# A change to a kernel

A Trainium2 kernel in raw Bass. Each change is traced through the code before it is run; then its result is given, and at the end why.

## The inputs

From the reference program:

~~~python
D_MODEL = 1024
BATCH = 1
SEQ = 256
DEPTH = 2
F32 = jnp.float32
PLE_DIM = 256
EPS = 1e-6
NEG = -1e30
TINY = 1e-30
SSD_W = D_MODEL
SSD_HEAD_DIM = 64
SSD_H = SSD_W // SSD_HEAD_DIM
SSD_G = 2
SSD_HG = SSD_H // SSD_G
SSD_N = 128
SSD_CONV = 5
SSD_XBC = SSD_W + 2 * SSD_G * SSD_N
SSD_CHUNK = 64
HG_W = D_MODEL
HG_HEAD_DIM = 128
HG_H = HG_W // HG_HEAD_DIM
HG_CHUNK = 16
ML_W = D_MODEL
ML_HEAD_DIM = 128
ML_H = ML_W // ML_HEAD_DIM
ML_CHUNK = 64
N_BRANCH = 3
D_FF = 2816
FFN_CONV = 3
IN_SIZES = (SSD_W, SSD_XBC, 2 * SSD_H,
            HG_W, 2 * HG_W, HG_W, HG_W,
            ML_W, ML_W, ML_W, 2 * ML_H, 2 * ML_H, ML_W,
            N_BRANCH * D_MODEL)
N_IN = sum(IN_SIZES)
DEPTH_2 = 1
MIX_WIDTH = D_MODEL
ATTN_WIDTH = MIX_WIDTH // 2
POOL_WIDTH = MIX_WIDTH - ATTN_WIDTH
N_DIFF_HEADS = 4
DIFF_HEAD_DIM = ATTN_WIDTH // (2 * N_DIFF_HEADS)
DIFF_VALUE_DIM = 2 * DIFF_HEAD_DIM
ROT_DIM = DIFF_HEAD_DIM // 4
ROPE_THETA = 500000.0
Q_BLOCK = 128
TOP_K_IN_GROUP = 2
def setup_inputs(seed=0):
    out = dict(first_inputs(seed))
    for name, value in second_inputs(seed + 1).items():
        if name != "x":
            out[name + "_2"] = value
    return out
def setup_inputs(seed=0):
    import zlib
    import numpy as np
    out = dict(_drawn_inputs(seed))
    spreads = {}
    factors = {'ssd_d': 6.849,
     'ssd_norm_g': 3.826,
     'hg_lb_raw': 5.278,
     'hg_norm_g': 6.539,
     'ml_i_bias': 8.0,
     'ml_norm_g': 7.413,
     'norm_ffn_g': 2.998,
     'ffn_conv_b': 3.005,
     'norm1_g_2': 8.0,
     'lambda_q1_2': 8.0,
     'lambda_k1_2': 8.0,
     'lambda_q2_2': 3.501,
     'lambda_k2_2': 8.0,
     'subln_g_2': 8.0,
     'pool_scale_2': 4.29,
     'norm2_g_2': 6.824,
     'b_router_group_2': 8.0,
     'b_router_expert_2': 8.0,
     'final_g_2': 2.957}
    for name, (base, spread) in spreads.items():
        noise = np.random.default_rng([zlib.crc32(name.encode()), seed]).standard_normal(out[name].shape)
        drawn = base * np.exp(spread * noise) if base else spread * noise
        out[name] = jnp.asarray(drawn.astype(out[name].dtype))
    for name, factor in factors.items():
        out[name] = (out[name] * factor).astype(out[name].dtype)
    return out
~~~

## The kernel

This version passes the check below. Parts that the changes do not touch are left out, as marked.

~~~python
from contextlib import ExitStack
import numpy as np
import concourse.bass as bass
from concourse import mybir
F32 = mybir.dt.float32
U32 = mybir.dt.uint32
F32R = mybir.dt.float32r
I32 = mybir.dt.int32
ONE_BITS = 0x3F800000
ALU = mybir.AluOpType
ACT = mybir.ActivationFunctionType
AX_X = mybir.AxisListType.X
P = 128
D = 1024
S = 256
KC = D // P
T = S // P
DEPTH = 2
# ... lines 19 to 33 left out
GBANKS = 3
# ... lines 35 to 42 left out
UNITS = len(KINDS)
# ... lines 44 to 61 left out
    use, out = 0, {}
# ... lines 63 to 78 left out
USE, USES = bank_uses()
# ... lines 80 to 104 left out
GROUPS, PER_GROUP = 4, 8
EXPERTS = GROUPS * PER_GROUP
# ... lines 107 to 113 left out
ROUTER = WOUT2 + 4
MOE = ROUTER + 1
# ... lines 116 to 124 left out
SLOTS = 32
# ... lines 126 to 167 left out
    one, zero = np.ones((P, P), np.float32), np.zeros((P, P), np.float32)
# ... lines 169 to 182 left out
    def __init__(self, sem, per_layer, credit=0):
        self.sem, self.per, self.credit = sem, per_layer, credit
    def at(self, lay, n):
        return lay * self.per + (self.credit + n)
class Steps:
    def __init__(self, eng, sem):
        self.eng, self.sem, self.n = eng, sem, 0
    def done(self, ins):
        ins.then_inc(self.sem, 1)
        self.n += 1
    def wait(self, back=0):
        self.eng.wait_ge(self.sem, self.n - back)
def program(nc, stream, par_d, con_d, x_d, par2_d, con2_d, out, upto=None):
    ctx = ExitStack()
    with ctx:
        def sb(name, shape, dt=F32):
            return ctx.enter_context(nc.sbuf_tensor(name, shape, dt))
        def sem(name):
            return ctx.enter_context(nc.semaphore(name))
        with nc.sbuf_tensor("ring", [P, RING, UNIT], F32) as ring, nc.sbuf_tensor("arena", [P, 130, S], F32) as arena:
            pass
        ring_r = sb("ring_r", [P, RING, UNIT], F32R)
        as_r, at = {}, 0
# ... lines 206 to 211 left out
        with nc.sbuf_tensor("u", [P, KC, S], F32) as u:
# ... lines 213 to 215 left out
        with nc.sbuf_tensor("place_of_parameters", [P, UNIT], F32) as par_place:
# ... lines 217 to 219 left out
        with nc.sbuf_tensor("place_of_rows", [P, UNIT], F32) as rows_place:
# ... lines 221 to 231 left out
        rstd = sb("rstd", [P, 2, 2, S])
        small = sb("small", [P, 256])
        rowt = sb("rowt", [EXPERTS, S])
        mod = sb("mod", [P, 80])
        eps = sb("eps", [P, 1])
        path = sb("path", [P, 1])
        def chunks(at, n):
            return arena[:, at:at + n, :]
# ... lines 240 to 244 left out
        def flat(at, n):
            return arena[:, at:at + n, :].rearrange("p c s -> p (c s)")
# ... lines 247 to 255 left out
        HID, FT, PLE, PLG = 8, (98, 100), 42, 50
# ... lines 257 to 263 left out
        PADA, PADB, EA, WA, WAT, RD = 28, 33, (38, 42), (46, 48), (50, 52), 54
        HIDE, UAGAIN, ROW = (0, 4), 8, 128
# ... lines 266 to 278 stand in the diff
        mtmp = arena[0:8, XTOK:XTOK + 6, :].rearrange("p (i d) s -> p i d s", d=2)
        rtmp = arena[0:96, XTOK + 6:XTOK + 8, :]
# ... lines 281 to 292 left out
        def high_at(n):
# ... lines 294 to 299 left out
            i -= len(SCAN)
# ... lines 301 to 306 stand in the diff
            return chunks_r(at, 16).rearrange("p (d h) s -> p d (h s)", d=2)[:, :, 0:4 * S]
        def scan_u(k, n):
# ... lines 309 to 323 left out
        def p2(name, i=0, n=1):
            at = PAR2[name]
            return flat(PAR2_AT, 3)[:, at + i:at + i + n]
# ... lines 327 to 329 left out
        par_in, con_in, stored = sem("par_landed"), sem("ones_landed"), sem("stored")
# ... lines 331 to 334 left out
        unit_done = signal("unit_done", UNITS)
        freed = [signal(f"bank{i}_read", USES_PER_BANK) for i in range(GBANKS)]
        center = signal("center_taps_done", 6 + 22)
        sq_ready = signal("squares_ready", 8)
        ss_ready = signal("square_sums_ready", 2)
        rs_ready = signal("rstd_ready", 2)
        u_ready = signal("u_ready", 16)
        ur_ready = signal("u_scaled_by_rstd", 4)
# ... lines 343 to 420 left out
        h_new = signal("h_sums_ready", 4)
# ... lines 422 to 425 left out
        rope_mm, rope_ok = sem("rope_turned"), sem("rope_done")
# ... lines 427 to 433 stand in the diff
        wb_mm, wb_free = sem("expert_row_spread"), sem("expert_up_read")
        e4_freed = sem("expert_bank3_read")
        gate_ok, hide_ok, y2_fin = sem("expert_gate"), sem("expert_hidden"), sem("x_final")
        utT, utT_cp = sem("u_transposed"), sem("u_by_token_copied")
# ... lines 438 to 442 left out
        ye_cp, wn_cp, s_sum = sem("slot_outputs_copied"), sem("slot_weights_copied"), sem("slots_summed")
        B2 = DEPTH * UNITS
        def done2(m):
            return unit_done.sem, B2 + m + 1
# ... lines 447 to 611 left out
        for at, n in enumerate(tail):
# ... lines 613 to 626 left out
        n_layers = DEPTH if second else 1
# ... lines 628 to 630 left out
        in_order = [m for k, n in sched for m in
                    ([n] if k in ("unit", "products") else [ADA1 + 2 * n, ADA1 + 2 * n + 1] if k == "ada" else [])]
# ... lines 633 to 643 stand in the diff
        @block.sync
        def _(sp):
            total = n_units if upto and not second else B2 + MOE
            sp.dma_start(con[:, 0:2 * P], con_d[:, 0:2 * P]).then_inc(con_in, 16)
            for n in range(RING):
                if n == 0:
                    sp.wait_ge(x_in[1], 16)
                part = KC * 96 if n == 0 else UNIT
                sp.dma_start(ring[:, n, 0:part], stream[n][:, 0:part]).then_inc(landed[n], 16)
            sp.dma_start(con[:, 2 * P:NKEPT], con_d[:, 2 * P:NKEPT]).then_inc(con_rest, 16)
            sp.dma_start(con_layers[:], con_d[:, NKEPT:NCON]).then_inc(con_rest, 16)
            looped = min(total, B2) // RING
            with sp.Fori(1, looped) as i:
                for r in range(RING):
                    sp.wait_ge(unit_done.sem, i * RING + (r - RING + 1))
                    sp.dma_start(ring[:, r, :], stream[i * RING + r]).then_inc(landed[r], 16)
# ... lines 660 to 678 left out
            if second:
# ... lines 680 to 688 left out
                sp.wait_ge(*done2(ROUTER))
                expert_unit(18)
                sp.wait_ge(utT, 4)
                expert_unit(19)
                for n in range(PLACES, 2 * PLACES):
                    sp.wait_ge(*done2(MOE + n - PLACES))
                    sp.dma_start(e_slot(n), stream[B2 + MOE + n]).then_inc(e_sem(n), 16)
                again = PLACES + E_ONCE
                rounds, rest = divmod(EXPERTS * 6 - 2 * PLACES, ERING)
                with sp.Fori(1, rounds + 1) as i:
                    for r in range(ERING):
                        sp.wait_ge(unit_done.sem, i * ERING + (B2 + MOE + again + r - ERING + 1))
                        sp.dma_start(e_slot(again + r), stream[i * ERING + (B2 + MOE + again + r)]).then_inc(e_landed[r], 16)
                for r in range(rest):
                    n = again + (rounds + 1) * ERING + r
# ... lines 704 to 712 stand in the diff
            pool.dma_start(mod[:, 64:72], par2_d[:, PAR2["c"]:PAR2["c"] + 8]).then_inc(par2_in, 16)
            for lay in range(n_layers):
# ... lines 715 to 724 left out
                for k in range(SSD_H):
                    if k >= 4:
                        pool.wait_ge(arg_ok.sem, arg_ok.at(lay, k - 3))
                    pool.dma_start(flat(SPREAD[k % 4], 2), rows_d[k:k + 1].broadcast_to([P, 2 * S])).then_inc(bc_in[k % 4], 16)
# ... lines 729 to 740 left out
        def _(pe):
# ... lines 742 to 747 left out
            def unit(lay, n):
# ... lines 749 to 771 left out
                bank = G[use % GBANKS]
# ... lines 773 to 1076 left out
            def norm2(n, pieces=range(4)):
                for j in pieces:
                    norm_sum(DEPTH, 4 * (n - 1), j)
# ... lines 1080 to 1244 left out
            for i in range(T):
                o = A[0][:, i * 64:i * 64 + 36]
                for k in range(KC):
                    if i == 0:
                        pe.wait_ge(u_ready.sem, u_ready.at(DEPTH, 2 * KC + k + 1))
                    for g in QUARTERS:
                        pe.matmul(o[g:g + 32], u[:, k, i * P + g:i * P + g + 32], w[:, k, 0:36], start=(k == 0), stop=False,
                                  skip_group_check=True)
                mm = pe.matmul(o, con[0:1, CON["ones"]:CON["ones"] + P], p2("b_route", 0, 36)[0:1], start=False, stop=True,
                               skip_group_check=True)
            mm.then_inc(unit_done.sem, 1)
            for q in range(4):
# ... lines 1257 to 1262 stand in the diff
                for j in range(T):
                    for g in QUARTERS:
                        pe.matmul(A[0][g:g + 32, 256 + 32 * i:288 + 32 * i], cn("fw", j * S + i * P + g, j * S + i * P + g + 32),
                                  member[:, j], start=(j == 0), stop=(j == T - 1), skip_group_check=True)
            for j in range(T):
                for g in QUARTERS:
# ... lines 1269 to 1287 stand in the diff
                    mm = pe.transpose(A[1][0:32, i * P:(i + 1) * P], small[:, 128 + 32 * i:160 + 32 * i], ident)
                mm.then_inc(r_T, 1)
# ... lines 1290 to 1295 left out
                with pe.Fori(0, (EXPERTS - 6) // 2) as i:
                    for a in range(2):
# ... lines 1298 to 1303 stand in the diff
                    pe.wait_ge(x_cp, q)
                for c in range(KC):
                    for i in range(T):
                        for g in QUARTERS:
                            mm = pe.matmul(G[1][g:g + 32, c * 2 * SLOTS:(c + 1) * 2 * SLOTS],
                                           utok[:, i, c * P + g:c * P + g + 32], pick2[:, i, :],
                                           start=(i == 0), stop=(i == T - 1), skip_group_check=True)
                mm.then_inc(x_mm, 1)
            def slot_gate_up(i, c):
# ... lines 1313 to 1318 left out
                for j in range(4):
# ... lines 1320 to 1322 left out
                    for k in range(2):
                        for g in QUARTERS:
                            mm = pe.matmul(G[0][g:g + 32, 0:S], xe[:, 2 * j + k, a * SLOTS:(a + 1) * SLOTS],
                                           w[:, k, g * 8:g * 8 + S], start=(j == k == 0), stop=(j == 3 and k == 1),
                                           skip_group_check=True)
# ... lines 1328 to 1343 left out
            def slot_down(i, c):
                r = i * 2
                pe.wait_ge(ht_cp, r + (c + 1))
                if c or not isinstance(r, int):
                    pe.wait_ge(ye_cp, r + c)
                for j in range(2):
# ... lines 1350 to 1352 left out
                    for k in range(2):
                        for g in QUARTERS:
                            mm = pe.matmul(G[2][g:g + 32, 0:S], hte[:, k, j, :],
                                           w[:, k, g * 8:g * 8 + S], start=(j == k == 0), stop=(j == 1 and k == 1),
                                           skip_group_check=True)
                    mm.then_inc(unit_done.sem, 1)
            def slot_sum(i, c):
# ... lines 1360 to 1371 stand in the diff
                pick_tokens(picks)
                slot_turn(i, c)
                slot_sum(i, c - 1)
                slot_down(i, c)
                slot_gate_up(i, c + 2)
                slot_turn(i, c + 1)
# ... lines 1378 to 1384 stand in the diff
                slot_turn(0, 0)
                pick_tokens(1)
# ... lines 1387 to 1392 stand in the diff
                with pe.Fori(0, PAIRS - 3) as i:
                    slot_pair(i, 4, i + 3)
                slot_gate_up(0, EXPERTS - 1)
                slot_turn(0, EXPERTS - 2)
                slot_sum(0, EXPERTS - 3)
                slot_down(0, EXPERTS - 2)
                slot_turn(0, EXPERTS - 1)
# ... lines 1400 to 1402 left out
            def moe_units(first, e_gate, e_down, start):
# ... lines 1404 to 1410 left out
                for j in range(4) if e_gate is not None else ():
# ... lines 1412 to 1414 left out
                    for b in range(4):
                        for c in range(2):
                            for k in range(2):
                                mm = pe.matmul(E4[b][:, c * S:(c + 1) * S], w[:, k, c * 512 + b * P:c * 512 + (b + 1) * P],
                                               arena[:, UAGAIN + 2 * j + k, :], start=(j == c == k == 0), stop=(j == 3 and k == 1),
                                               skip_group_check=True)
# ... lines 1421 to 1426 left out
                for j in range(2):
# ... lines 1428 to 1430 left out
                    for ch in range(KC):
                        for k in range(2):
                            mm = pe.matmul(A[ch // 2][:, ch % 2 * S:ch % 2 * S + S], w[:, k, ch * P:(ch + 1) * P],
                                           arena[:, HIDE[par_e] + 2 * j + k, :],
                                           start=(start and ch % 2 == 0 and j == k == 0),
                                           stop=False, skip_group_check=True)
                    mm.then_inc(unit_done.sem, 1)
                    n += 1
            pe.wait_ge(path_ok, 1)
            some_over = pe.value_load(path[0:1, 0:1].bitcast(I32), min_val=0, max_val=ONE_BITS)
            with pe.If(some_over == 0):
# ... lines 1442 to 1448 stand in the diff
            def unit(lay, n):
# ... lines 1450 to 1453 left out
                act.wait_ge(unit_done.sem, unit_done.at(lay, POS[n] + 1))
                if kind == "hi":
                    for i in range(T):
                        use = USE[n - 1 + i]
                        act.activation(hvtok[:, i, j // 2 * 512:j // 2 * 512 + 512], G[use % GBANKS][:, :], ACT.Copy)\
                            .then_inc(freed[use % GBANKS].sem, 1)
# ... lines 1460 to 1472 left out
                bank, f = G[USE[n] % GBANKS], freed[USE[n] % GBANKS]
                if kind == "rows":
                    act.activation(rows[:, :], bank[0:96, 0:S], ACT.Identity, bias=pc("row_b")[0:96]).then_inc(f.sem, 1)
                elif kind in ("xbc", "up"):
# ... lines 1477 to 1479 left out
                    for c in range(2):
# ... lines 1481 to 1484 left out
                        a = act.activation(arena[:, dst, :], bank[:, c * S:(c + 1) * S], ACT.Identity,
                                           scale=pc(wn, ch * width + width // 2), bias=pc(bn, ch))
# ... lines 1487 to 1498 left out
            def prime():
                act.preload_act_table_set("natural_log_exp_and_others")
# ... lines 1501 to 1512 left out
            def item(kind, k, lay):
# ... lines 1514 to 1600 left out
                elif kind == "ssd_log":
                    act.wait_ge(yss.sem, yss.at(lay, 1))
                    act.activation(rstd[:, 0].rearrange("p a s -> p (a s)"), A[0][:, :], ACT.Ln, scale=2.0 / D,
                                   bias=eps[:, 0:1]).then_inc(yln.sem, 1)
                elif kind == "ssd_root":
                    act.wait_ge(yln.sem, yln.at(lay, 1))
                    act.activation(rstd[:, 1].rearrange("p a s -> p (a s)"), rstd[:, 0].rearrange("p a s -> p (a s)"), ACT.Exp,
                                   scale=-0.5).then_inc(yrs.sem, 1)
# ... lines 1609 to 1656 left out
                elif kind in ("split", "hi"):
# ... lines 1658 to 1667 left out
                    elif k == OF["up"]:
                        act.wait_ge(unit_done.sem, unit_done.at(lay, POS[last("bh")] + 1))
                    act.activation(high(k), scan_high_or_low(k, ring[:, POS[k] % RING, :]), ACT.Copy).then_inc(whi_ok.sem, 1)
                elif kind == "u_high":
                    act.wait_ge(hqk.sem, hqk.at(lay, 9))
                    for j in range(4):
                        act.activation(scan_u(2 * j, 2).rearrange("p c s -> p (c s)"), u[:, 2 * j:2 * j + 2, :].rearrange("p c s -> p (c s)"),
                                       ACT.Copy).then_inc(uhi_ok.sem, 1)
                elif kind == "hsplit":
                    act.wait_ge(hid_ok.sem, hid_ok.at(lay, k + 1))
                    act.activation(flat_r(HIDHI + k, 1), arena[:, HID + k, :], ACT.Copy)\
                        .then_inc(hhi_ok.sem, 1)
                elif kind == "hid":
                    act.wait_ge(*evac(lay, OF["up"] + k))
# ... lines 1682 to 1696 stand in the diff
                act.wait_ge(ss_ready.sem, ss_ready.at(DEPTH, n))
                rstd_of(A[4][:, 0:S], rstd[:, 0, 0, :], rstd[:, 1, 0, :], D, rs_ready)
            def modulate2(n):
                for c in range(KC if n == 2 else 6):
                    act.wait_ge(ur_ready.sem, ur_ready.at(n - 2, c // 2 + 1))
                    scale, shift = ((48, 0), (56, 24))[n - 2]
                    act.activation(u[:, c, :], u[:, c, :], ACT.Identity, scale=mod[:, scale + c:scale + c + 1],
                                   bias=mod[:, shift + c:shift + c + 1]).then_inc(u_ready.sem, 1)
# ... lines 1705 to 1721 left out
            def exps(hd):
# ... lines 1723 to 1725 left out
                for i in range(T):
                    for c in range(2):
                        n = 4 * (hd % 2) + 2 * c + i
                        act.activation(arena[:, EA[hd % 2] + 2 * c + i, :], A[hd % 2 * 2 + c][:, i * S:(i + 1) * S], ACT.Exp,
                                       scale=HD2 ** -0.5, bias=small[:, 8 + n:9 + n],
                                       accum_out=small[:, 16 + n:17 + n]).then_inc(sc_exp, 1)
# ... lines 1732 to 1762 left out
            act.activation(flat(SQ, 4), flat(O2, 4), ACT.Square).then_inc(o2_sq, 1)
            prime()
            act.wait_ge(o2_ss, 1)
            for n in range(2):
                a = act.activation(flat(RD + 2 * n, 2), A[2 + n][:, :], ACT.Ln, scale=1.0 / P, bias=eps[:, 0:1])
# ... lines 1768 to 1774 stand in the diff
                return
            act.wait_ge(r_sh, 1)
            act.activation(small[:, 8:16], small[:, 0:8], ACT.Exp).then_inc(r_exp, 1)
            act.wait_ge(r_sh, 2)
            act.activation(small[:, 18:20], small[:, 16:18], ACT.Exp).then_inc(r_exp, 1)
            for q in range(4):
# ... lines 1781 to 1789 stand in the diff
                    act.activation(arena[:, HIDE[0] + j, :], E4[j][:, 0:S], ACT.Silu).then_inc(gate_ok, 1)
                gate_again(0, 1)
# ... lines 1792 to 1797 stand in the diff
                    act.wait_ge(hide_ok, e * 4 + (j + 1))
                    act.activation(arena[:, HIDE[parity] + j, :], E4[j][:, 0:S], ACT.Silu).then_inc(gate_ok, 1)
            def slots_in(q):
                act.wait_ge(x_mm, q + 1)
                act.activation(flat(XE, 2), G[1][:, :], ACT.Copy).then_inc(x_cp, 1)
            def gate(r, c):
                act.wait_ge(unit_done.sem, r * 6 + (B2 + MOE + (6 * c + 2 if c or not isinstance(r, int) else 4)))
# ... lines 1805 to 1839 stand in the diff
            V = nc.vector
            stt, tt, ts = V.scalar_tensor_tensor, V.tensor_tensor, V.tensor_scalar
            def taps(lay, n, width, wn, chans, dsts):
                bank, f = G[USE[n] % GBANKS], freed[USE[n] % GBANKS]
# ... lines 1844 to 1858 left out
            def unit(lay, n):
# ... lines 1860 to 1874 left out
                bank, f = G[USE[n] % GBANKS], freed[USE[n] % GBANKS]
# ... lines 1876 to 1894 left out
            def decay_args(k, lay, e, spread, col, ready):
                w, row = flat(e, 3), flat(spread, 2)
# ... lines 1897 to 1912 left out
            def item(kind, k, lay):
# ... lines 1914 to 2249 left out
                elif kind == "ple_add":
                    dve.wait_ge(*evac(lay, OF["pleg"] + k))
                    dve.wait_ge(ple_cp.sem, ple_cp.at(lay, 1))
                    g = flat(PLG + 2 * k, 2)
                    st.done(tt(g, g, flat(PLE + 2 * k, 2), ALU.mult))
                    st.wait()
                    tt(g, g, h[:, 2 * k:2 * k + 2, :].rearrange("p c s -> p (c s)"), ALU.add).then_inc(h_new.sem, 1)
            def norm2(n, scale, shift):
# ... lines 2258 to 2269 stand in the diff
                        .then_inc(ur_ready.sem, 1)
            V.memset(eps[:], EPS).then_inc(eps_set, 1)
# ... lines 2272 to 2277 left out
            for k in range(PAIRS1):
                dve.wait_ge(*evac(DEPTH - 1, ADA1 + 2 * k))
# ... lines 2280 to 2404 left out
            turned(3)
            for n in (3, 4, 5):
# ... lines 2407 to 2413 stand in the diff
                dve.wait_ge(*done2(m))
                for c in range(2):
                    n = 2 * (m - WOUT2) + c
                    ins = stt(h[:, n, :], OUT_BANK[m - WOUT2][:, c * S:(c + 1) * S], mod[:, 16 + n:17 + n], h[:, n, :], ALU.mult, ALU.add)
                ins.then_inc(h_new.sem, 1)
            norm2(3, 56, 24)
            dve.wait_ge(ur_ready.sem, ur_ready.at(1, 4))
            dve.wait_ge(u_ready.sem, u_ready.at(DEPTH, 2 * KC + 6))
            for c in (6, 7):
                ts(u[:, c, :], u[:, c, :], mod[:, 56 + c:57 + c], mod[:, 24 + c:25 + c], ALU.mult, ALU.add).then_inc(u_ready.sem, 1)
# ... lines 2424 to 2497 left out
            ts(path[:, 0:1], small[:, 36:37], SLOTS + 0.5 if upto != "dense" else 0.5, None, ALU.is_gt).then_inc(path_ok, 1)
# ... lines 2499 to 2501 left out
            def dense():
# ... lines 2503 to 2506 left out
                with dve.Fori(0, (EXPERTS - 2) // 2) as i:
                    for a in range(2):
# ... lines 2509 to 2514 stand in the diff
                tt(arena[0:32, ROW, :], rowt[:, :], one[:, e, :].broadcast_to([32, S]), ALU.mult).then_inc(r_wT, 1)
# ... lines 2516 to 2528 left out
            def slot_hidden(r, c):
                dve.wait_ge(sg_ok, r + (c + 1))
                if c or not isinstance(r, int):
                    dve.wait_ge(ht_mm, r + c)
                tt(arena[0:64, HSE, :], arena[0:64, SGE, :], G[0][64:128, 0:S], ALU.mult).then_inc(hs_ok, 1)
            def slot_turned(r, c):
                dve.wait_ge(ht_mm, r + (c + 1))
                V.tensor_copy(flat(HTE, 1)[:, 0:4 * SLOTS], A[4][:, 0:4 * SLOTS]).then_inc(ht_cp, 1)
# ... lines 2537 to 2542 stand in the diff
            def pair_picks(q):
                iota = c2("iota", 0, SLOTS).rearrange("p (i e s) -> p i e s", i=1, e=1).broadcast_to(ITEMS)
                at = slots2[:, :, q, :].rearrange("p i (e s) -> p i e s", s=1).broadcast_to(ITEMS)
                if not isinstance(q, int) or q:
                    dve.wait_ge(x_mm, q)
                    dve.wait_ge(pkw_ok, q)
                tt(pick, at, iota, ALU.is_equal).then_inc(pick_ok, 1)
            def pair_weights(q):
# ... lines 2551 to 2554 left out
                tt(pickw, pick, w, ALU.mult).then_inc(pkw_ok, 1)
            def compact():
                pair_picks(0)
                pair_weights(0)
                pair_picks(1)
                slot_hidden(0, 0)
# ... lines 2561 to 2576 stand in the diff
            with dve.If(some_over == 0):
# ... lines 2578 to 2588 stand in the diff
def units_by_token(w):
    return w.reshape(2, 4, P, 2, 512).transpose(3, 0, 2, 1, 4).reshape(4, P, UNIT)
def by_channel(v):
    return v.reshape(-1, P).T
def layer_units(i, lay, ada):
    sizes = (("z", D), ("xbc", 1536), ("dt", 32), ("hq", D), ("hf", 2 * D), ("hi", D), ("hg", D), ("mq", D), ("mk", D),
             ("mv", D), ("mi", 16), ("mf", 16), ("mo", D), ("gates", 3 * D))
    seg, at = {}, 0
# ... lines 2597 to 2668 left out
def kernel(**inputs):
# ... lines 2670 to 2681 left out
    nc = _bacc.Bacc("TRN2", target_bir_lowering=False, num_devices=1)
    args = [nc.dram_tensor(name, a.shape, F32, kind="ExternalInput").ap() for name, a in arrays.items()]
# ... lines 2684 to 2687 stand in the diff
~~~

## The check

Each version is built for the chip and then run in the instruction-level simulator with its race detector on. The run must end, and the outputs must be finite and agree with the reference within bounds. A version can fail by a data race, a semaphore race, a deadlock, NaN or inf, wrong values, a read of memory that it has not written, or a refusal by the build. The simulator fills memory that was never written with NaN and refuses most reads of bytes that still belong to an earlier tile.

## Change 1, to the kernel above

~~~diff
--- before.py
+++ after.py
@@ -266,13 +266,16 @@
         ADA, ROPE = (60, 62), 104
         LOGITS, ROUTE, MEMBER = 124, 125, 127
         ADA_L = (66, 96, 16)
-        UTOK, XE, SGE, HSE, HTE, YE, PK, PKW, WNOW = 0, 8, 10, 11, 12, 13, 129, 128, (14, 15)
+        UTOK, XE, SGE, HSE, HTE, YE, PICKS, GAIN, WNOW = 0, 8, 10, 11, 12, 13, 129, 128, (14, 15)
         ONCE_AT = {2: 64, 3: 72, 4: 80, 5: 88, 6: 96, 7: 32}
         E_AT = {0: 40, 1: 48, 2: 56, 3: 24, 7: 16, 8: 104, 9: 112}
         E_RING = {4: WOUT2 + 1, 5: WOUT2 + 2, 6: WOUT2 + 3, 10: ROUTER}
         CON2_AT, PAR2_AT = 114, 121
-        banks = [ctx.enter_context(nc.psum_tensor(f"bank{i}", [P, 512], F32)) for i in range(8)]
-        G, A = banks[:GBANKS], banks[GBANKS:]
+        def bank(i):
+            return ctx.enter_context(nc.psum_tensor(f"bank{i}", [P, 512], F32))
+        G = [bank(i) for i in range(GBANKS)]
+        four = ctx.enter_context(nc.psum_tensor("banks_by_token", [P, 4, 512], F32))
+        A = [four[:, q, :] for q in range(4)] + [bank(GBANKS + 4)]
         E4 = G + [A[4]]
         ident = con[:, CON["ident"]:CON["ident"] + P]
         ones = con[:, CON["ones"]:CON["ones"] + P]
@@ -301,6 +304,8 @@
             return WHI2[i % 3] if i < len(MID) else WHI[(i - len(MID)) % 3]
         def high_before(n):
             return [m for m in SPLIT if m < n and high_at(m) == high_at(n)][-1:]
+        def by_token(q, t):
+            return four[:, q:q + 2, t * S:(t + 1) * S]
         def halves(at, b):
             return chunks(at, 16).rearrange("p (d h) s -> p d (h s)", d=2)[:, :, 4 * b * S:4 * (b + 1) * S]
         def halves_r(at):
@@ -427,7 +432,8 @@
         v2T, v2T_cp = sem("v2_transposed"), sem("v2_copied")
         sc_ok, sc_max, sc_exp, w2_ok = sem("scores_ready"), sem("score_maxima"), sem("score_exps"), sem("diff_weights_ready")
         w2T, w2T_cp, o2_ok = sem("diff_weights_transposed"), sem("diff_weights_copied"), sem("diff_sums")
-        o2_sq, o2_ss, o2_rs, o2_fin = sem("diff_squares"), sem("diff_square_sums"), sem("diff_rstd"), sem("diff_out")
+        o2_sq, o2_ss, o2_fin = sem("diff_squares_then_rstd"), sem("diff_square_sums"), sem("diff_out")
+        gain_ok = sem("x_scaled_by_gain")
         pool_d, pool_mm, pool_fin = sem("pool_means"), sem("pool_products"), sem("pool_out")
         r_sh, r_exp, r_w, r_T, r_wT = (sem(f"route_{n}") for n in
                                              ("shifted", "exps", "weights", "transposed", "rows"))
@@ -633,11 +639,12 @@
         n_units = len(in_order)
         assert in_order == ORDER[:n_units] and (upto and not second or n_units == UNITS)
         utok = flat(UTOK, 8).rearrange("p (i n) -> p i n", i=T)
-        pick, pickw = (flat(at, 1)[:, 0:4 * SLOTS].rearrange("p (i e s) -> p i e s", i=T, e=2) for at in (PK, PKW))
-        pick2 = flat(PK, 1)[:, 0:4 * SLOTS].rearrange("p (i n) -> p i n", i=T)
+        pick, pickw = (flat(PICKS, 1)[:, at:at + 4 * SLOTS].rearrange("p (i e s) -> p i e s", i=T, e=2) for at in (0, 4 * SLOTS))
+        pick2 = flat(PICKS, 1)[:, 0:4 * SLOTS].rearrange("p (i n) -> p i n", i=T)
         xe = flat(XE, 2).rearrange("p (c n) -> p c n", c=KC)
         hte = flat(HTE, 1)[:, 0:4 * SLOTS].rearrange("p (b h s) -> p b h s", b=2, h=2)
         PAIRS = EXPERTS // 2
+        final_gain = rstd[:].rearrange("p a b s -> p (a b s)")
         rows_d = nc.dram_tensor("rows_scratch", (SSD_H + ML_H, 2 * S), F32, kind="Internal").ap()
         block = ctx.enter_context(nc.Block())
         assert 12 == ERING and B2 % RING == 0
@@ -704,9 +711,9 @@
                     sp.wait_ge(*done2(MOE + n - ERING))
                     sp.dma_start(e_slot(n), stream[B2 + MOE + n]).then_inc(e_landed[r], 16)
             if not upto or upto == "dense":
-                for n in range(2):
-                    sp.wait_ge(y2_fin, 5 + n)
-                    sp.dma_start(out[:, n * 4 * S:(n + 1) * 4 * S], flat(4 * n, 4)).then_inc(stored, 16)
+                for n in range(T):
+                    sp.wait_ge(*((gain_ok, 3), (y2_fin, 1))[n])
+                    sp.dma_start(out[:, n * D:(n + 1) * D], flat(UTOK + 4 * n, 4)).then_inc(stored, 16)
                 sp.wait_ge(stored, 32)
         @block.gpsimd
         def _(pool):
@@ -1257,6 +1264,10 @@
                 for c in range(4):
                     mm = pe.transpose(A[1 + q][:, c * P:(c + 1) * P], u[:, q % 2 * 4 + c, q // 2 * P:(q // 2 + 1) * P], ident)
                 mm.then_inc(utT, 1)
+            for c in range(KC):
+                mm = pe.matmul(G[c // 4][:, c % 4 * P:(c % 4 + 1) * P], p2("fin2_g", c).broadcast_to([P, P]), ident,
+                               start=True, stop=True)
+            mm.then_inc(utT, 1)
             pe.wait_ge(r_mem, 1)
             member = flat(MEMBER, 1)[:, 0:64].rearrange("p (i n) -> p i n", i=T)
             for i in range(T):
@@ -1269,19 +1280,30 @@
                     mm = pe.matmul(A[0][g:g + 32, 320:352], ones[:, g:g + 32], member[:, j], start=(j == 0), stop=(j == T - 1),
                                    skip_group_check=True)
             mm.then_inc(r_cum, 1)
+            for c in range(KC):
+                g = c // 2 * 32
+                mm = pe.matmul(G[2][g:g + 32, c % 2 * P:(c % 2 + 1) * P], mod[:, 40 + c:41 + c].broadcast_to([P, 32]), ident,
+                               start=True, stop=True)
+            mm.then_inc(utT, 1)
+            def h_by_token():
+                for t in range(T):
+                    for c in range(KC):
+                        mm = pe.matmul(A[c // 2][:, t * S + c % 2 * P:t * S + (c % 2 + 1) * P], h[:, c, t * P:(t + 1) * P], ident,
+                                       start=(t == 0 and c % 2 == 0), stop=False, skip_group_check=True)
+                return mm
             def spread_row(e):
                 pe.wait_ge(wb_free, e + 1)
                 pe.wait_ge(r_wT, e + 2)
                 pe.matmul(A[4][:, 0:S], ones[0:32, :], arena[0:32, ROW, :], start=True, stop=True).then_inc(wb_mm, 1)
             def dense():
-                pe.wait_ge(utT_cp, 4)
+                pe.wait_ge(utT_cp, 7)
                 for q in range(4):
                     for c in range(2):
                         for i in range(T):
                             mm = pe.transpose(A[1 + q][:, c * S + i * P:c * S + (i + 1) * P],
                                               utok[:, i, (2 * q + c) * P:(2 * q + c + 1) * P], ident)
                     mm.then_inc(utT, 1)
-                pe.wait_ge(utT_cp, 8)
+                pe.wait_ge(utT_cp, 11)
                 moe_units((0, 0), 0, None, False)
                 pe.wait_ge(r_w, 1)
                 for i in range(T):
@@ -1298,6 +1320,8 @@
                         moe_units((i, 34 + 6 * a), i * 2 + (a + 6), (i * 2 + (a + 5), (a + 1) % 2), False)
                         spread_row(i * 2 + (a + 6))
                 moe_units((0, UNITS2 - MOE - 2), None, (EXPERTS - 1, 1), False)
+                pe.wait_ge(h_new.sem, h_new.at(DEPTH, 8))
+                h_by_token().then_inc(ss_ready.sem, 1)
             def pick_tokens(q):
                 pe.wait_ge(pick_ok, q + 1)
                 if not isinstance(q, int) or q:
@@ -1360,12 +1384,11 @@
                 r = i * 2
                 pe.wait_ge(ye_cp, r + (c + 1))
                 pe.wait_ge(wn_cp, r + (c + 1))
-                start = isinstance(r, int) and c == 0
-                for n in range(2):
+                for t in range(T):
                     for g in QUARTERS:
                         row = slice(g, g + 32)
-                        mm = pe.matmul(A[g // 32][:, n * S:n * S + S], flat(YE, 1)[row, n * P:(n + 1) * P],
-                                       arena[row, WNOW[c % 2], :], start=(start and n == 0), stop=False, skip_group_check=True)
+                        mm = pe.matmul(A[g // 32][:, t * S:(t + 1) * S], arena[row, WNOW[c % 2], t * P:(t + 1) * P],
+                                       flat(YE, 1)[row, :], start=False, stop=False, skip_group_check=True)
                 mm.then_inc(s_sum, 1)
             def slot_pair(i, c, picks):
                 slot_gate_up(i, c + 1)
@@ -1378,7 +1401,7 @@
                 slot_sum(i, c)
                 slot_down(i, c + 1)
             def compact():
-                pe.wait_ge(utT_cp, 4)
+                pe.wait_ge(utT_cp, 7)
                 pick_tokens(0)
                 slot_gate_up(0, 0)
                 slot_gate_up(0, 1)
@@ -1387,6 +1410,7 @@
                 slot_down(0, 0)
                 slot_gate_up(0, 2)
                 slot_turn(0, 1)
+                h_by_token()
                 slot_sum(0, 0)
                 slot_down(0, 1)
                 slot_pair(0, 2, 2)
@@ -1442,7 +1466,6 @@
                 compact()
             with pe.Else():
                 dense()
-            norm2(4)
         @block.scalar
         def _(act):
             st = Steps(act, act_step)
@@ -1682,15 +1705,11 @@
                     act.activation(arena[:, FT[k % 2], :], arena[:, FT[k % 2], :], ACT.Silu).then_inc(silu_ok.sem, 1)
             def norm2(n):
                 x = h[:].rearrange("p c s -> p (c s)")
-                if n == 4:
-                    prime()
                 for j in range(4 if n > 1 else 0):
                     if n == 2:
                         act.wait_ge(u_ready.sem, u_ready.at(DEPTH, 2 * j + 2))
                     elif n == 3:
                         act.wait_ge(h_new.sem, h_new.at(DEPTH, j + 1))
-                    elif n == 4:
-                        act.wait_ge(y2_fin, j + 1)
                     if n == 3 and j == 2:
                         prime()
                     act.activation(flat(SQ + 2 * j, 2), x[:, j * 512:(j + 1) * 512], ACT.Square).then_inc(sq_ready.sem, 1)
@@ -1768,7 +1787,7 @@
             st.done(a)
             st.wait()
             for n in range(2):
-                act.activation(flat(RD + 2 * n, 2), flat(RD + 2 * n, 2), ACT.Exp, scale=-0.5).then_inc(o2_rs, 1)
+                act.activation(flat(RD + 2 * n, 2), flat(RD + 2 * n, 2), ACT.Exp, scale=-0.5).then_inc(o2_sq, 1)
             norm2(3)
             modulate2(3)
             if upto == "attn":
@@ -1781,9 +1800,15 @@
                 act.wait_ge(utT, q + 1)
                 act.activation(utok[:, q // 2, q % 2 * 512:q % 2 * 512 + 512], A[1 + q][:, :], ACT.Copy)\
                     .then_inc(utT_cp, 1)
+            act.wait_ge(utT, 5)
+            act.wait_ge(ur_ready.sem, ur_ready.at(1, 4))
+            for n in range(2):
+                act.activation(final_gain[:, n * 512:(n + 1) * 512], G[n][:, :], ACT.Copy).then_inc(utT_cp, 1)
+            act.wait_ge(utT, 6)
+            act.activation(flat(GAIN, 1), G[2][:, 0:S], ACT.Copy).then_inc(utT_cp, 1)
             def dense():
                 for q in range(4):
-                    act.wait_ge(utT, 5 + q)
+                    act.wait_ge(utT, 7 + q)
                     act.activation(flat(UAGAIN + 2 * q, 2), A[1 + q][:, :], ACT.Copy).then_inc(utT_cp, 1)
                 act.wait_ge(*done2(MOE + 3))
                 for j in range(4):
@@ -1792,6 +1817,8 @@
                 with act.Fori(0, EXPERTS // 2 - 1) as i:
                     gate_again(i * 2 + 1, 0)
                     gate_again(i * 2 + 2, 1)
+                prime()
+                act.wait_ge(ss_ready.sem, ss_ready.at(DEPTH, 4))
             def gate_again(e, parity):
                 act.wait_ge(unit_done.sem, e * 6 + (B2 + MOE + 8))
                 for j in range(4):
@@ -1805,35 +1832,38 @@
                 if c or not isinstance(r, int):
                     act.wait_ge(hs_ok, r + c)
                 act.activation(arena[0:64, SGE, :], G[0][0:64, 0:S], ACT.Silu).then_inc(sg_ok, 1)
-            def outputs(r, c):
-                act.wait_ge(unit_done.sem, r * 6 + (B2 + MOE + (6 * c + 10 if c < EXPERTS - 1 else 6 * EXPERTS)))
-                if c or not isinstance(r, int):
-                    act.wait_ge(ye_cp, r + c)
-                act.activation(arena[:, YE, :], G[2][:, 0:S], ACT.Copy).then_inc(ye_cp, 1)
             def compact():
                 slots_in(0)
                 gate(0, 0)
                 gate(0, 1)
                 slots_in(1)
-                outputs(0, 0)
                 gate(0, 2)
-                outputs(0, 1)
                 with act.Fori(0, PAIRS - 2) as i:
                     gate(i * 2, 3)
                     slots_in(i + 2)
-                    outputs(i * 2, 2)
                     gate(i * 2, 4)
-                    outputs(i * 2, 3)
                 gate(0, EXPERTS - 1)
-                outputs(0, EXPERTS - 2)
-                outputs(0, EXPERTS - 1)
+                prime()
+                act.wait_ge(s_sum, EXPERTS)
             act.wait_ge(path_ok, 1)
             some_over = act.value_load(path[0:1, 0:1].bitcast(I32), min_val=0, max_val=ONE_BITS)
             with act.If(some_over == 0):
                 compact()
             with act.Else():
                 dense()
-            norm2(4)
+            for side in range(2):
+                if side:
+                    act.wait_ge(gain_ok, 1)
+                for t in range(T):
+                    ins = act.activation(flat(XE + 4 * side + 2 * t, 2).rearrange("p (q n) -> p q n", q=2), by_token(2 * side, t), ACT.Square,
+                                         accum_out=small[:, 40 + 2 * side + t:41 + 2 * side + t])
+                ins.then_inc(sq_ready.sem, 1)
+            act.wait_ge(gain_ok, 2)
+            st.done(act.activation(small[:, 46:48], small[:, 44:46], ACT.Ln, scale=1.0 / D, bias=eps[:, 0:1]))
+            st.wait()
+            act.activation(small[:, 48:50], small[:, 46:48], ACT.Exp, scale=-0.5).then_inc(rs_ready.sem, 1)
+            act.wait_ge(rs_ready.sem, rs_ready.at(DEPTH, 4))
+            act.activation(flat(UTOK + 4, 4), flat(UTOK + 4, 4), ACT.Identity, scale=small[:, 49:50]).then_inc(y2_fin, 1)
         @block.vector
         def _(dve):
             st = Steps(dve, dve_step)
@@ -2258,12 +2288,8 @@
                 dve.wait_ge(rs_ready.sem, rs_ready.at(DEPTH, n))
                 if shift is None:
                     for c in range(KC):
-                        ins = stt(h[:, c, :] if n == 1 else arena[:, c, :], (chunks(PLG, KC) if n == 1 else h)[:, c, :], p2(scale, c),
-                                  rstd[:, 1, 0, :], ALU.mult, ALU.mult)
-                        if n == 1:
-                            ins.then_inc(u_ready.sem, 1)
-                        if n != 1 and c in (3, KC - 1):
-                            ins.then_inc(y2_fin, 1)
+                        stt(h[:, c, :], chunks(PLG, KC)[:, c, :], p2(scale, c), rstd[:, 1, 0, :], ALU.mult, ALU.mult)\
+                            .then_inc(u_ready.sem, 1)
                     return
                 for j in range(4):
                     tt(u[:, 2 * j:2 * j + 2, :], h[:, 2 * j:2 * j + 2, :], rstd[:, 1, 0:1, :].broadcast_to([P, 2, S]), ALU.mult)\
@@ -2407,7 +2433,7 @@
                 dve.wait_ge(freed[PAIR_BANK[n][0]].sem, PAIR_BANK[n][1] + 1)
             st.done(stt(mod[:, 56:64], mod[:, 32:40], 1.0, p2("n2_g", 0, 8), ALU.add, ALU.mult))
             for hd in range(HEADS2):
-                dve.wait_ge(o2_rs, hd // 2 + 1)
+                dve.wait_ge(o2_sq, hd // 2 + 2)
                 ins = stt(arena[:, O2 + hd, :], arena[:, O2 + hd, :], mod[:, 73:74], arena[:, RD + hd, :], ALU.mult, ALU.mult)
             ins.then_inc(o2_fin, 1)
             for m in range(WOUT2, ROUTER):
@@ -2509,6 +2535,11 @@
                         dve.wait_ge(unit_done.sem, (i * 2 + a) * 6 + (B2 + MOE + 10))
                         hidden(i * 2 + (a + 2), a)
                 dve.wait_ge(*done2(UNITS2 - 1))
+                for c in range(KC):
+                    ins = stt(h[:, c, :], A[c // 2][:, c % 2 * S:c % 2 * S + S], mod[:, 40 + c:41 + c], h[:, c, :], ALU.mult, ALU.add)
+                    if c % 2:
+                        ins.then_inc(h_new.sem, 1)
+                dve.wait_ge(ss_ready.sem, ss_ready.at(DEPTH, 4))
             def hidden(e, parity):
                 one = ident[0:32, 0:32].rearrange("p (e o) -> p e o", o=1)
                 dve.wait_ge(r_wT, e + 1)
@@ -2537,6 +2568,11 @@
                 if c >= 2 or not isinstance(r, int):
                     dve.wait_ge(s_sum, r + (c - 1))
                 V.tensor_copy(arena[:, WNOW[c % 2], :], A[4][:, S:2 * S]).then_inc(wn_cp, 1)
+            def outputs(r, c):
+                dve.wait_ge(unit_done.sem, r * 6 + (B2 + MOE + (6 * c + 10 if c < EXPERTS - 1 else 6 * EXPERTS)))
+                if not c and isinstance(r, int):
+                    dve.wait_ge(utT_cp, 7)
+                tt(arena[:, YE, :], G[2][:, 0:S], arena[:, GAIN, :], ALU.mult).then_inc(ye_cp, 1)
             slots2 = slot.rearrange("p i (q e) -> p i q e", e=2)
             w2 = small[:, 128:192].rearrange("p (i q e) -> p i q e", i=T, e=2)
             ITEMS = [P, T, 2, SLOTS]
@@ -2561,16 +2597,20 @@
                 for e in range(2):
                     slot_turned(0, e)
                     slot_hidden(0, e + 1)
+                    outputs(0, e)
                 with dve.Fori(0, PAIRS - 2) as i:
                     pair_weights(i + 1)
                     pair_picks(i + 2)
                     for a in range(2):
                         slot_turned(i * 2, 2 + a)
                         slot_hidden(i * 2, 3 + a)
+                        outputs(i * 2, 2 + a)
                 pair_weights(PAIRS - 1)
                 slot_turned(0, EXPERTS - 2)
                 slot_hidden(0, EXPERTS - 1)
+                outputs(0, EXPERTS - 2)
                 slot_turned(0, EXPERTS - 1)
+                outputs(0, EXPERTS - 1)
                 dve.wait_ge(s_sum, EXPERTS)
             dve.wait_ge(path_ok, 1)
             some_over = dve.value_load(path[0:1, 0:1].bitcast(I32), min_val=0, max_val=ONE_BITS)
@@ -2578,11 +2618,23 @@
                 compact()
             with dve.Else():
                 dense()
-            for c in range(KC):
-                ins = stt(h[:, c, :], A[c // 2][:, c % 2 * S:c % 2 * S + S], mod[:, 40 + c:41 + c], h[:, c, :], ALU.mult, ALU.add)
-                if c % 2:
-                    ins.then_inc(y2_fin, 1)
-            norm2(4, "fin2_g", None)
+            scaled = flat(UTOK, 8).rearrange("p (t q n) -> p q t n", t=T, q=4)
+            gain = final_gain.rearrange("p (q t n) -> p q t n", q=4, t=1)
+            for side in (1, 0):
+                q = slice(2 * side, 2 * side + 2)
+                if not side:
+                    dve.wait_ge(sq_ready.sem, sq_ready.at(DEPTH, 12 + 1))
+                ins = tt(scaled[:, q], four[:, q, :].rearrange("p q (t n) -> p q t n", t=T), gain[:, q].broadcast_to([P, 2, T, S]),
+                         ALU.mult)
+                if side:
+                    ins.then_inc(gain_ok, 1)
+                else:
+                    st.done(ins)
+            dve.wait_ge(sq_ready.sem, sq_ready.at(DEPTH, 12 + 2))
+            st.wait()
+            tt(small[:, 44:46], small[:, 40:42], small[:, 42:44], ALU.add).then_inc(gain_ok, 1)
+            dve.wait_ge(rs_ready.sem, rs_ready.at(DEPTH, 4))
+            ts(flat(UTOK, 4), flat(UTOK, 4), small[:, 48:49], None, ALU.mult).then_inc(gain_ok, 1)
 def units(w):
     n = w.shape[1]
     return w.reshape(KC, P, n // UC, UC).transpose(2, 1, 0, 3).reshape(n // UC, P, UNIT)
@@ -2684,4 +2736,4 @@
     out = nc.dram_tensor("out", (P, KC * S), F32, kind="ExternalOutput").ap()
     program(nc, *args, out)
     r = _run(nc, [arrays], core_ids=[0])
-    return r.results[0]["out"].reshape(P, KC, S).transpose(2, 1, 0).reshape(1, S, D)
+    return r.results[0]["out"].reshape(P, T, D).transpose(1, 0, 2).reshape(1, S, D)
~~~

### Trace

**Step 1. The hunks, in order.**
- Names: `PK, PKW` (129, 128) become `PICKS` 129 and `GAIN` 128. PSUM becomes `G` (3 banks), `four` ([P,4,512]) and one more bank; `A[0..3]` are slices of `four`.
- `by_token(q, t)` is a view of two banks.
- `o2_rs` is merged into `o2_sq`; `gain_ok` is new.
- `pick`/`pickw` share chunk 129. `final_gain` is a view of `rstd`.
- sync: the output goes out by token, on `gain_ok` 3 and `y2_fin` 1.
- PE: final gain into G[0], G[1]; `mod` gain into G[2]; `h_by_token`; `utT`/`utT_cp` counts; `slot_sum` operands swapped; `norm2(4)` gone.
- ACT: three gain copies, `outputs` removed, `prime` and waits at branch ends, a new tail.
- DVE: `outputs` added, the h update moved into `dense`, a new tail.
- Host: new reshape.

**Step 2. PSUM space and slices.** 3 + 4 + 1 banks is 8, and `four` takes 2 KiB per q, so each `A[q]` is one bank if allocation follows order. Each matmul output stays inside one `A[q]`. The local `bank = G[...]` in `unit` only shadows the new helper.

**Step 3. `o2_sq`.** Square increments to 1, then the two Exp instructions to 2 and 3, all on ACT. DVE waits `hd // 2 + 2`: heads 0,1 wait for 2, heads 2,3 for 3. That equals the old `o2_rs` 1 and 2, shifted by one.

**Step 4. Gain matmuls.** `p2("fin2_g", c).broadcast_to([P, P])` is the stationary operand and ident the moving one, so out[m,n] = fin2_g[n,c]. Column c%4·128+n of G[c//4] is channel c·128+n. Repeated `start=True` in a bank clears only bits, not data, as the Trainium skill's PSUM page states, so earlier columns survive. For G[2], g = c//2·32 and columns c%2·128: quadrant q holds channels 256q to 256q+255.

Are G[0..2] free? PE has passed `u_ready.at(DEPTH, 2*KC+k+1)`, which follows DVE's h update and norm2(3); any earlier bank reader by left-out code cannot be seen beyond that. PAR2 at 121..123 was still read at the very end by the old code, and so was `mod[:, 40+c]`.

**Step 5. Copies of the gains.** `utT` reaches 4, 5, 6; ACT waits 5 and 6. `utT_cp` reaches 4, 6, 7. Is `rstd` still being read? DVE's norm2(3) reads it and increments `ur_ready`; `ur_ready.at(1, 4)` is the last of these, and ACT waits for it. Dense: PE raises `utT` to 7..10 and ACT waits `7 + q`; copies reach 11 and PE waits 11. Both branches wait `utT_cp` 7 before G is rewritten. Chunk 128's users in left-out lines are not visible.

**Step 6. `h_by_token`.** Stationary h[:, c, tokens], moving ident: out[token, n] = h channel c·128+n. Bank c//2, column t·256 + c%2·128. `start` holds only at t=0 and c even, once per bank; later writes find bits clear and overwrite, and all 512 columns on 128 partitions end with the bit set. Is A[1..4] still being read by the utok copies? `utT_cp` 7 closes that. A[0]'s routing counts were read by DVE before `pick_ok`, on which PE has waited. h has no compact writer now.

**Step 7. `slot_sum`.** Stationary WNOW[row, t·128..] is 32×128, moving YE[row, :] is 32×256, output [128 tokens, 256 channels] in A[g//32]. YE's quadrant g came from `w[:, k, g * 8:g * 8 + S]`, channels 256·(g/32) onward, which is the bank's channel range and GAIN's. `start=False` adds to h. Different row tiles use different banks, so the row-tile collision rule is kept.

**Step 8. `outputs` on DVE.** `tt(YE, G[2], GAIN)` has one PSUM input, legal. `utT_cp` 7 orders GAIN. First trip: gate_up 0 and 1 give 8, down 0 gives 10, equal to 6·0+10. Second: gate_up 2 gives 14, down 1 gives 16. c=30: 128+62 = 190. c=31: 192. Does outputs(c) overwrite YE under slot_sum(c-1)? PE issues slot_sum(c-1) before slot_down(c), and matmuls complete in program order, so the `unit_done` wait closes it. G[2] reuse: slot_down(c) waits `ye_cp` c.

**Step 9. Possible cycle.** DVE order is turned(0), hidden(1), outputs(0), turned(1), hidden(2), outputs(1). outputs(0) needs down(0), which needs `ht_cp` 1 from turned(0). hidden(2) needs gate(2) at count 14, which precedes slot_turn(1) on PE. outputs(1) needs sum(0), which needs `ye_cp` 1 and `wn_cp` 1, both earlier. Middle: turned(2) waits `s_sum` 1; hidden(3) needs gate 3 at 20; outputs(2) needs 22, reached after sum(1) with `ye_cp` 2. Delayed pair_picks(2) is needed first by pick_tokens(2), after down(1). Last: turned(31) needs `s_sum` 30, and sum(29) precedes down(30). No cycle appears.

**Step 10. Dense end.** `h_new` reaches 4 from WOUT2 and 8 from the new loop; PE waits 8, so A is read before it is rewritten. `ss_ready` 4 then releases ACT and DVE. It is incremented only in dense and waited on only there.

**Step 11. Tail.** ACT side 0 reads A0, A1 while DVE side 1 reads A2, A3: different banks. ACT waits `gain_ok` 1 before A2, A3; DVE waits `sq_ready` 13 before A0, A1. norm2 up to 3 accounts for 12 squares, so 13 and 14 fit. Squares go to chunks 8..15; their readers end before `s_sum` 32 or `ss_ready` 4. `scaled` fills 0..7, likewise free. The tt patterns have three free dims [2,2,256], as in `ITEMS`.

Sums: 40+t plus 42+t give 44+t; `st.wait()` also finishes the side-0 product before `gain_ok` 2. ACT roots into 48..49, scales chunks 4..7 (t=1) by 49, DVE chunks 0..3 by 48. `accum_out` must sum both free dims of [P,2,256]; the Trainium skill says it adds along the free dim, so this is the least documented point. `st` after the If relies on left-out `hidden` and `pair_weights` lines not stepping it; shown lines do not.

**Step 12. Output.** sync waits `gain_ok` 3 for t=0 and `y2_fin` 1 for t=1. Host reshape (P,T,D) → (T,P,D) gives token t·128+p. Correct.

**Step 13. Weighing.** No fault found. The riskiest new access is DVE's write of YE, closed by `dve.wait_ge(unit_done.sem, ...)`; next is the bank swap, closed by `sq_ready` 13 and `gain_ok` 1. Remaining risk lies in left-out uses of chunk 128 and in the two-dim accumulation. The forecast is a pass.

Verdict before the run: it passes the check (chance of passing: 83 in 100).

### Result

The version passed the check. It also gave the right result on a Trainium2 chip.

## Why change 1 passed

A near version failed with a data race:

~~~text
PsumBankConflict: PSUM bank conflict (core 0): PE WRITE(bank3) and the earlier PE WRITE(bank3) both use PSUM bank 3, partitions 0-31, and nothing orders them: the earlier instruction is PE instruction #11956 and engine PE is only synchronized with PE instructions through #11891. PSUM collision: two Tensor Engine matmuls from different row tiles (stationary operands at SBUF partitions 0 and 32, tiling mode 32x128) write the same PSUM bank quadrant (partitions 0-127 and 0-127) without ordering. The PE array runs different row tiles of one tiling mode concurrently; on trn2 this is NRT error 1004 (PSUM_COLLISION) at 4 or more fp32 columns per matmul and silently wrong sums at 1-2 columns.
[cut]
~~~

From that version to this one (the hunks that bear on the fault; 4 others are left out):

~~~diff
--- before.py
+++ after.py
@@ -272,6 +272,9 @@
         E_RING = {4: WOUT2 + 1, 5: WOUT2 + 2, 6: WOUT2 + 3, 10: ROUTER}
         CON2_AT, PAR2_AT = 114, 121
-        banks = [ctx.enter_context(nc.psum_tensor(f"bank{i}", [P, 512], F32)) for i in range(8)]
-        G, A = banks[:GBANKS], banks[GBANKS:]
+        def bank(i):
+            return ctx.enter_context(nc.psum_tensor(f"bank{i}", [P, 512], F32))
+        G = [bank(i) for i in range(GBANKS)]
+        four = ctx.enter_context(nc.psum_tensor("banks_by_token", [P, 4, 512], F32))
+        A = [four[:, q, :] for q in range(4)] + [bank(GBANKS + 4)]
         E4 = G + [A[4]]
         ident = con[:, CON["ident"]:CON["ident"] + P]
@@ -302,4 +305,6 @@
         def high_before(n):
             return [m for m in SPLIT if m < n and high_at(m) == high_at(n)][-1:]
+        def by_token(q, t):
+            return four[:, q:q + 2, t * S:(t + 1) * S]
         def halves(at, b):
             return chunks(at, 16).rearrange("p (d h) s -> p d (h s)", d=2)[:, :, 4 * b * S:4 * (b + 1) * S]
@@ -1284,6 +1289,6 @@
                 for t in range(T):
                     for c in range(KC):
-                        mm = pe.matmul(A[2 * t + c // 4][:, c % 4 * P:(c % 4 + 1) * P], h[:, c, t * P:(t + 1) * P], ident,
-                                       start=(c % 4 == 0), stop=False, skip_group_check=True)
+                        mm = pe.matmul(A[c // 2][:, t * S + c % 2 * P:t * S + (c % 2 + 1) * P], h[:, c, t * P:(t + 1) * P], ident,
+                                       start=(t == 0 and c % 2 == 0), stop=False, skip_group_check=True)
                 return mm
             def spread_row(e):
@@ -1382,6 +1387,6 @@
                 for t in range(T):
                     for g in QUARTERS:
-                        row, q = slice(g, g + 32), g // 32
-                        mm = pe.matmul(A[2 * t + q // 2][:, q % 2 * S:q % 2 * S + S], arena[row, WNOW[c % 2], t * P:(t + 1) * P],
+                        row = slice(g, g + 32)
+                        mm = pe.matmul(A[g // 32][:, t * S:(t + 1) * S], arena[row, WNOW[c % 2], t * P:(t + 1) * P],
                                        flat(YE, 1)[row, :], start=False, stop=False, skip_group_check=True)
                 mm.then_inc(s_sum, 1)
@@ -1847,15 +1852,17 @@
             with act.Else():
                 dense()
-            for b in range(2 * T):
-                act.activation(flat(XE + 2 * b, 2), A[b][:, :], ACT.Square, accum_out=small[:, 40 + b:41 + b])\
-                    .then_inc(sq_ready.sem, 1)
-            act.wait_ge(sq_ready.sem, sq_ready.at(DEPTH, 8 + 2 * T + 1))
+            for side in range(2):
+                if side:
+                    act.wait_ge(gain_ok, 1)
+                for t in range(T):
+                    ins = act.activation(flat(XE + 4 * side + 2 * t, 2).rearrange("p (q n) -> p q n", q=2), by_token(2 * side, t), ACT.Square,
+                                         accum_out=small[:, 40 + 2 * side + t:41 + 2 * side + t])
+                ins.then_inc(sq_ready.sem, 1)
+            act.wait_ge(gain_ok, 2)
             st.done(act.activation(small[:, 46:48], small[:, 44:46], ACT.Ln, scale=1.0 / D, bias=eps[:, 0:1]))
             st.wait()
             act.activation(small[:, 48:50], small[:, 46:48], ACT.Exp, scale=-0.5).then_inc(rs_ready.sem, 1)
             act.wait_ge(rs_ready.sem, rs_ready.at(DEPTH, 4))
-            for t in range(T):
-                o = flat(UTOK + 4 * t + 2, 2)
-                act.activation(o, o, ACT.Identity, scale=small[:, 48 + t:49 + t]).then_inc(y2_fin, 1)
+            act.activation(flat(UTOK + 4, 4), flat(UTOK + 4, 4), ACT.Identity, scale=small[:, 49:50]).then_inc(y2_fin, 1)
         @block.vector
         def _(dve):
@@ -2612,14 +2619,21 @@
             with dve.Else():
                 dense()
-            for b in range(2 * T):
-                ins = tt(flat(UTOK + 2 * b, 2), A[b][:, :], final_gain[:, b % 2 * 512:(b % 2 + 1) * 512], ALU.mult)
-            st.done(ins)
-            dve.wait_ge(sq_ready.sem, sq_ready.at(DEPTH, 8 + 2 * T))
-            tt(small[:, 44:46], small[:, 40:43:2], small[:, 41:44:2], ALU.add).then_inc(sq_ready.sem, 1)
+            scaled = flat(UTOK, 8).rearrange("p (t q n) -> p q t n", t=T, q=4)
+            gain = final_gain.rearrange("p (q t n) -> p q t n", q=4, t=1)
+            for side in (1, 0):
+                q = slice(2 * side, 2 * side + 2)
+                if not side:
+                    dve.wait_ge(sq_ready.sem, sq_ready.at(DEPTH, 12 + 1))
+                ins = tt(scaled[:, q], four[:, q, :].rearrange("p q (t n) -> p q t n", t=T), gain[:, q].broadcast_to([P, 2, T, S]),
+                         ALU.mult)
+                if side:
+                    ins.then_inc(gain_ok, 1)
+                else:
+                    st.done(ins)
+            dve.wait_ge(sq_ready.sem, sq_ready.at(DEPTH, 12 + 2))
+            st.wait()
+            tt(small[:, 44:46], small[:, 40:42], small[:, 42:44], ALU.add).then_inc(gain_ok, 1)
             dve.wait_ge(rs_ready.sem, rs_ready.at(DEPTH, 4))
-            st.wait()
-            for t in range(T):
-                o = flat(UTOK + 4 * t, 2)
-                ts(o, o, small[:, 48 + t:49 + t], None, ALU.mult).then_inc(rs_ready.sem, 1)
+            ts(flat(UTOK, 4), flat(UTOK, 4), small[:, 48:49], None, ALU.mult).then_inc(gain_ok, 1)
 def units(w):
     n = w.shape[1]
~~~

The easiest place to break is `slot_sum`. Its stationary operand `arena[row, WNOW[c % 2], t * P:(t + 1) * P]` starts at SBUF partition 0, 32, 64 or 96, so the four matmuls of one t are four row tiles with 128-partition outputs.

The PSUM page and the message state the same rule: different row tiles of one tiling mode must not write one bank quadrant unordered. In the near version `A[2 * t + q // 2]` sent quadrants 0 and 1 to one bank. For t = 0 that is `A[0]`, which is bank3 with three G banks in front. The message names bank3 and stationary partitions 0 and 32; the source pair is therefore likely g = 0 and g = 32 of `slot_sum`, though it prints only an instruction number. Disjoint columns do not help, because the rule is per bank and quadrant.

Here `A[g // 32][:, t * S:(t + 1) * S]` gives each row tile its own bank and puts t in the columns. All experts keep that mapping. `h_by_token` seeds the same layout, starting each bank once with `start=(t == 0 and c % 2 == 0)`. `by_token` on ACT and `four[:, q, :]` on DVE read it back across two banks at a time.

The trace in hindsight. The forecast was right, and step 7 decided it: "Different row tiles use different banks". Step 13 ranked the YE write and the bank swap above it.

Step 10's last sentence holds for the count `ss_ready` 4, which is its subject. It would not hold for the whole semaphore, since `norm2` on ACT also waits with `ss_ready.at(DEPTH, n)`, but now only for n up to 3.

Step 11's "12 squares" rests partly on left-out lines: the printed ACT `norm2` issues four each for n = 2 and 3, which is 8, and none for n = 1. `norm_sum(DEPTH, 4 * (n - 1), j)` fits a base of 12. The near version's `8 + 2 * T` is also 12, so that wait was likely met early (not run); the passing `12 + 2` is not.

The pass settles the doubts about chunk 128 and the two-dimension accumulation for the branch taken; which branch ran is not printed.

To carry over. When matmuls whose stationary operands start at different 32-partition rows get a new output layout, check that no two row tiles of one tiling mode write one PSUM bank quadrant unordered, even at disjoint columns.
